# A change to a kernel

A Trainium2 kernel in raw Bass for eight cores. Each change is traced through the code before it is run; then its result is given, and at the end why.

## The inputs

From the reference program:

~~~python
D_MODEL = 1024
BATCH = 8
SEQ = 8192
DEPTH = 1
EPS = 1e-6
D_FF = 2816
A_WIDTH = 1024
A_GROUPS = 8
A_GROUP_DIM = A_WIDTH // A_GROUPS
A_CHUNK = 128
B_HEADS = 4
B_KEY_DIM = D_MODEL // 2
B_VAL_DIM = D_MODEL
B_HEAD_K = B_KEY_DIM // B_HEADS
B_HEAD_V = B_VAL_DIM // B_HEADS
B_GATE_RANK = 16
B_GATE_TAU = 16.0
B_CHUNK = 64
IN_SIZES = (A_WIDTH, A_WIDTH,
            B_KEY_DIM, B_KEY_DIM,
            B_VAL_DIM, B_VAL_DIM,
            B_GATE_RANK,
            2 * D_MODEL)
D_IN = sum(IN_SIZES)
kernel_name = "hybrid_gmlp_gla_macaron_block"
def setup_inputs(seed: int = 0) -> dict:
    key = jax.random.key(seed)
    ks = iter(jax.random.split(key, 32))
    L = DEPTH
    def w(shape, fan_in):
        return jax.random.normal(next(ks), shape, jnp.float32) * fan_in ** -0.5
    def gain(shape):
        return 1.0 + 0.1 * jax.random.normal(next(ks), shape, jnp.float32)
    def small(shape, scale):
        return scale * jax.random.normal(next(ks), shape, jnp.float32)
    return {
        "x": jax.random.normal(next(ks), (BATCH, SEQ, D_MODEL), jnp.float32),
        "ffn1_norm": gain((L, D_MODEL)),
        "ffn1_w_in": w((L, D_MODEL, 2 * D_FF), D_MODEL),
        "ffn1_w_out": w((L, D_FF, D_MODEL), D_FF),
        "mix_norm": gain((L, D_MODEL)),
        "w_in": w((L, D_MODEL, D_IN), D_MODEL),
        "b_gate": small((L, 2 * D_MODEL), 0.1),
        "a_ln_gain": gain((L, A_WIDTH)),
        "a_ln_bias": small((L, A_WIDTH), 0.02),
        "a_w_s": w((L, A_GROUPS, A_CHUNK, A_CHUNK), A_CHUNK),
        "a_b_s": gain((L, A_GROUPS, A_CHUNK)),
        "b_w_alpha": w((L, B_GATE_RANK, B_KEY_DIM), B_GATE_RANK),
        "b_b_alpha": small((L, B_KEY_DIM), 0.5),
        "b_head_norm": gain((L, B_HEADS, B_HEAD_V)),
        "w_proj_a": w((L, A_WIDTH, D_MODEL), A_WIDTH),
        "w_proj_b": w((L, B_VAL_DIM, D_MODEL), B_VAL_DIM),
        "w_o": w((L, D_MODEL, D_MODEL), D_MODEL),
        "ffn2_norm": gain((L, D_MODEL)),
        "ffn2_w_in": w((L, D_MODEL, 2 * D_FF), D_MODEL),
        "ffn2_w_out": w((L, D_FF, D_MODEL), D_FF),
        "final_norm": gain((D_MODEL,)),
    }
~~~

## The kernel

This version passes the check below. Parts that the changes do not touch are left out, as marked.

~~~python
import numpy as np
from contextlib import ExitStack
import concourse.bass as bass
import concourse.mybir as mybir
from concourse.bass_utils import run_bass_kernel_spmd
F32 = mybir.dt.float32
BF16 = mybir.dt.bfloat16
AF = mybir.ActivationFunctionType
ALU = mybir.AluOpType
AX = mybir.AxisListType
D = 1024
DFF = 2816
NF = DFF // 128
T = 512
SEQ = 8192
EPS = 1e-6
QSCALE = 128 ** -0.5
NRING = 4
PAD = 128
C_U, C_VA, C_Q, C_K, C_VB, C_R, C_ALR, C_G = 0, 1024, 2048, 2560, 3072, 4096, 5120, 5136
MW_NAMES = ["k", "q", "vb0", "vb1", "va0", "va1", "r0", "r1", "u0", "u1",
            "g0", "p0", "g1", "p1", "g2", "p2", "g3", "p3", "wo0", "wo1"]
MW = {n: i for i, n in enumerate(MW_NAMES)}
TAB_SET = {"exp": "natural_log_exp_and_others", "silu": "silu_and_others", "gelu": "gelu_and_others"}
SHARED = {
    "v_setup": ("zero", "negh", "smask_1", "wm", "ws_part", "nba", "tabA", "t_zero", "ident", "hgh"),
    "v_norm": ("sums_read", "rs_part", "rs_moved", "rs_sum", "rs_spread", "rstd"),
    "v_first": ("in_scaled", "in_gated", "row_a_scaled", "row_a_out"),
# ... lines 29 to 39 left out
    "t_end": ("end_mm", "end_sum"),
    "t_attn": ("sc_mm", "kv_mm", "o_mm", "kt_mm", "ss_mm"),
    "t_gate": ("g_mm", "pa_mm", "pb_mm"),
}
SEMAPHORE = {name: group for group, names in SHARED.items() for name in names}
class Signals:
    def __init__(self, nc, es, known):
        self.nc, self.es, self.known = nc, es, known
        self.sems, self.count, self.found = {}, {}, {}
    def sem(self, name):
        if name not in self.sems:
            self.sems[name] = self.es.enter_context(self.nc.semaphore(name))
            self.count[name] = 0
        return self.sems[name]
    def up(self, name, *key):
        group = SEMAPHORE.get(name, name)
        s = self.sem(group)
        self.count[group] += 1
        self.found[(name,) + key] = (group, self.count[group])
        return s, 1
    def dma(self, name, *key):
        s = self.sem(name)
        self.count[name] += 16
        self.found[(name,) + key] = (name, self.count[name])
        return s, 16
    def same(self, new, old):
        self.found[new] = self.found[old]
    def at(self, name, *key):
        if self.known is None:
            return self.sem("counting"), 1
        name, value = self.known[(name,) + key]
        return self.sem(name), value
    def put(self, key, what):
        self.found[key] = what
    def get(self, *key):
        return 0 if self.known is None else self.known[key]
def write_program(nc, es, S, n_pass):
    LAST = n_pass - 1
    def dram_in(name, shape):
        return nc.dram_tensor(name, list(shape), F32, kind="ExternalInput").ap()
# ... lines 80 to 94 left out
    y_d = nc.dram_tensor("y", [n_pass, 4, 128, 2 * T], F32, kind="ExternalOutput").ap()
    w_scr = {k: nc.dram_tensor("s_" + k, [v.shape[0], 128, v.shape[2] + PAD], BF16, kind="Internal").ap()
             for k, v in w_src.items()}
    rs_d = nc.dram_tensor("s_rs", [4, T], F32, kind="Internal").ap()
    def sb(name, shape, dt):
        return es.enter_context(nc.sbuf_tensor("sb_" + name, list(shape), dt))
    X = [sb(f"x{i}", (128, 8, T), F32) for i in range(3)]
    H = [sb(f"h{i}", (128, 8, T), BF16) for i in range(2)]
    Bt = sb("Bt", (128, NF, T), BF16)
    uT = sb("uT", (128, 8, T), BF16)
    mt = sb("mt", (128, 8, T), BF16)
    vbm = sb("vbm", (128, 8, 512), BF16)
    ogT = sb("ogT", (128, 8, T), BF16)
    kptm = sb("kptm", (128, 4, 4, 128), BF16)
    EE = sb("EE", (128, 8192), BF16)
    ring = sb("ring", (128, NRING, 4096), BF16)
# ... lines 111 to 122 left out
    ones_b = sb("ones_b", (128, 128), BF16)
    ident = sb("ident", (128, 128), BF16)
    smask = sb("smask", (128, T), BF16)
    cols = sb("cols", (128, 96), F32)
# ... lines 127 to 130 left out
    ps = [es.enter_context(nc.psum_tensor(f"ps{b}", [128, 512], F32)) for b in range(8)]
    CN = {"F1": 0, "MX": 8, "F2": 16, "FIN": 24}
    CN_BG, CN_HG, CN_LG, CN_LB, CN_BA = 32, 48, 64, 72, 80
# ... lines 134 to 139 left out
    def bn6(s):
        return small[:, 56 + 24 * s:68 + 24 * s]
    def mv(s):
        return small[:, 68 + 24 * s:70 + 24 * s]
# ... lines 144 to 146 left out
    def Gv(s, half):
        return Gf[:, s * 1024 + half * 512:s * 1024 + half * 512 + 512]
    def G2(s):
        return Gf[:, s * 1024:s * 1024 + 1024]
    def E1(h):
        return EEf[:, 1024 * h:1024 * h + 512]
    def E2(h):
        return EEf[:, 1024 * h + 512:1024 * h + 1024]
    def Sbf(s):
        return EE[:, 1024 * s:1024 * s + 1024]
    def scm(s):
        return EE[:, 4096 + 512 * s:4096 + 512 * s + 512]
    def Gt(t):
        return Gf[:, 512 * t:512 * t + 512]
    def rh(h):
        return EEf[:, 2048 + 512 * h:2048 + 512 * h + 512]
    def sp_t(m):
        return EEf[:, 512 * (m % 4):512 * (m % 4) + 512]
    def qo(h):
        return mt[:, h, :]
    def kp(h):
        return mt[:, 4 + h, :]
    def tok(s):
        return slice(s * 128, (s + 1) * 128)
    Td = {"uT": uT[:], "mt": mt[:], "vbm": vbm[:],
          "ogT": ogT[:],
          "kptm": kptm[:].rearrange("p h s n -> p h (s n)"),
          "EE": EE[:].rearrange("p (c n) -> p c n", c=16)}
    hid = {0: [Bt[:, c, :] for c in range(NF)],
           1: [Td[n][:, c, :] for n, k in (("uT", 8), ("mt", 8), ("vbm", 6)) for c in range(k)],
           2: [Td["vbm"][:, 6, :], Td["vbm"][:, 7, :]] + [Td["ogT"][:, c, :] for c in range(8)] +
              [Td["kptm"][:, c, :] for c in range(4)] + [Td["EE"][:, 8 + c, :] for c in range(8)]}
    Hx = [H[0][:], H[1][:], EE[:, 0:4096].rearrange("p (c n) -> p c n", c=8)]
    mtf, vbmf = mt[:].rearrange("p c n -> p (c n)").bitcast(F32), vbm[:].rearrange("p c n -> p (c n)").bitcast(F32)
    first = [[EEf[:, 1024 * q:1024 * q + 1024] for q in range(4)],
             [Gf[:, 1536 + 1024 * q:2560 + 1024 * q] for q in range(4)],
# ... lines 183 to 200 left out
    def slot_of(u):
        return place[u] % NRING
    def wview(u, k, n):
        return ring[:, slot_of(u), 0:k * n].rearrange("p (k n) -> p k n", k=k)
    def buf(x):
        return x % 3
    def tensor_program(e):
        held = [None] * 8
        turn = [0]
        def bank(mm, key, freed):
            b = turn[0] % 8
            turn[0] += 1
            if held[b]:
                e.wait_ge(*S.at(*held[b]))
            held[b] = freed
            S.put(("bank", mm) + key, b)
            return b
        def weights(u):
            e.wait_ge(*S.at("w_in", *u))
            return wview(u, NF, 128) if u[1] in ("f1o", "f2o") else wview(u, 8, 512)
        def unit_done(u, mm, *key):
            S.same(("unit",) + u, (mm,) + key)
        def rows(out, W, cs, rhs, n=8):
            ins = None
            for kc in range(n):
                ins = e.matmul(out, W[:, kc, cs], rhs(kc), start=kc == 0, stop=kc == n - 1)
            return ins
        def col(i):
            return slice(i * 128, i * 128 + 128)
        def first_unit(blk, j):
            u = ("F1A", "f1i", j)
            W = wview(u, 8, 512)
# ... lines 233 to 252 left out
        def in_unit(blk, j):
            u = ("F1A", "f1i", j)
            W = weights(u) if j > 2 else wview(u, 8, 512)
# ... lines 256 to 266 left out
        def row_a(m, blk):
            u = ("F1A", "f1o", m)
            W = weights(u)
            b = bank("row_a", (blk, m), ("row_a_out", blk, m))
            for kc in range(NF):
                if m == 0 and kc in (0, 14, 18, 20, 21):
                    e.wait_ge(*S.at("in_gated", blk, {0: 13, 14: 17, 18: 19, 20: 20, 21: 21}[kc]))
                ins = e.matmul(ps[b][:], W[:, kc, :], hid[blk][kc], start=kc == 0, stop=kc == NF - 1)
            ins.then_inc(*S.up("row_a", blk, m))
            unit_done(u, "row_a", blk, m)
        def ws_sums(part):
            for half in range(2):
                b = bank("ws_sum", (part, half), ("tabA", part))
                e.wait_ge(*S.at("ws_part", part))
                ins = e.matmul(ps[b][:], ones_b[:], ws_part[:, half * 512:half * 512 + 512])
            ins.then_inc(*S.up("ws_sum", part))
        def decay_alr(blk, hi):
            b = bank("alr_mm", (blk,), ("alr4", blk))
            e.wait_ge(*S.at("norm_h", "MX", blk, 7))
            for kc in range(8):
                j = kc % 4
                ins = e.matmul(ps[b][32 * j:32 * j + 32, :], walr[:, kc, :], H[hi][:, kc, :],
                               start=kc < 4, stop=kc >= 4, tile_position=(0, 32 * j))
            ins.then_inc(*S.up("alr_mm", blk))
        def decay_heads(blk, heads):
            bs = {h: bank("dec_mm", (blk, h), ("dec_exp", blk, h)) for h in heads}
            e.wait_ge(*S.at("alr", blk))
            for h in heads:
                rw = slice(32 * h, 32 * h + 32)
                ins = e.matmul(ps[bs[h]][:], wal4[rw, h * 128:h * 128 + 128], alr[rw, :], tile_position=(32 * h, 0))
                ins.then_inc(*S.up("dec_mm", blk, h))
        def scores(p, s):
            b = bank("sc_mm", (p, s), ("scm", p, s))
            e.wait_ge(*S.at("k_dec", p, 3))
            e.wait_ge(*S.at("q_dec", p, 3))
            for h in range(4):
                ins = e.matmul(ps[b][:, col(h)], kp(h)[:, tok(s)], qo(h)[:, tok(s)])
            ins.then_inc(*S.up("sc_mm", p, s))
        def k_transposed(p, s):
            b = bank("kt_mm", (p, s), ("kt", p, s))
            e.wait_ge(*S.at("k_dec", p, 3))
            if p == 0:
                e.wait_ge(*S.at("ident"))
            for h in range(4):
                ins = e.transpose(ps[b][:].bitcast(BF16)[:, 128 * h:128 * h + 128], kp(h)[:, tok(s)], ident[:])
            ins.then_inc(*S.up("kt_mm", p, s))
        def kv(p, s):
            e.wait_ge(*S.at("kt", p, s))
            for hp in range(2):
                b = bank("kv_mm", (p, s, hp), ("t_new", p, s, 2 * hp + 1))
                e.wait_ge(*S.at("vb", p, s, hp))
                for h in (2 * hp, 2 * hp + 1):
                    o = (h % 2) * 256
                    ins = e.matmul(ps[b][:, o:o + 256], kptm[:, h, s, :], vbm[:, 2 * s + hp, o:o + 256])
                ins.then_inc(*S.up("kv_mm", p, s, hp))
        def tok_pair(p, hi, s, names, mm, freed):
            for half in range(2):
                u = (p, "mw", MW[names[half]])
                b = bank(mm, (p, s, half), (freed, p, s, half))
                W = weights(u)
                for kc in range(8):
                    ins = e.matmul(ps[b][:], H[hi][:, kc, tok(s)], W[:, kc, :], start=kc == 0, stop=kc == 7)
                ins.then_inc(*S.up(mm, p, s, half))
                unit_done(u, mm, p, s, half)
        def attn_out(p, t):
            h, vh = divmod(t, 2)
            o = (h % 2) * 256 + vh * 128
            b = bank("o_mm", (p, t), ("og", p, t))
            for s in range(4):
                if t == 0:
                    e.wait_ge(*S.at("scm", p, s))
                    e.wait_ge(*S.at("sbf", p, s, 3))
                e.matmul(ps[b][:, tok(s)], vbm[:, 2 * s + h // 2, o:o + 128], scm(s)[:, col(h)], start=True, stop=False)
                ins = e.matmul(ps[b][:, tok(s)], Sbf(s)[:, 128 * t:128 * t + 128], qo(h)[:, tok(s)], start=False,
                               stop=True)
            ins.then_inc(*S.up("o_mm", p, t))
        def head_sums(p):
            b = bank("ss_mm", (p,), ("ss_ln", p))
            for vh in range(2):
                for h in range(4):
                    e.wait_ge(*S.at("o_sq", p, 2 * h + vh))
                    ins = e.matmul(ps[b][32 * h:32 * h + 32, :], ones_b[:, 0:32], ogT[:, 2 * h + vh, :],
                                   start=vh == 0, stop=vh == 1, tile_position=(0, 32 * h))
            ins.then_inc(*S.up("ss_mm", p))
        def mixer(p, hi):
            uk, uq = (p, "mw", MW["k"]), (p, "mw", MW["q"])
            W = weights(uk)
            for h in range(4):
                b = bank("k_mm", (p, h), ("k_dec", p, h))
                for kc in range(8):
                    if h == 0:
                        e.wait_ge(*S.at("norm_h", "MX", p, kc))
                    ins = e.matmul(ps[b][:], W[:, kc, col(h)], H[hi][:, kc, :], start=kc == 0, stop=kc == 7)
                ins.then_inc(*S.up("k_mm", p, h))
            unit_done(uk, "k_mm", p, 3)
            W = weights(uq)
            for h in range(4):
                b = bank("q_mm", (p, h), ("q_dec", p, h))
                rows(ps[b][:], W, col(h), lambda kc: H[hi][:, kc, :]).then_inc(*S.up("q_mm", p, h))
            unit_done(uq, "q_mm", p, 3)
            tok_pair(p, hi, 0, ("vb0", "vb1"), "vb_mm", "vb")
            scores(p, 0)
            k_transposed(p, 0)
            scores(p, 1)
            k_transposed(p, 1)
            tok_pair(p, hi, 1, ("vb0", "vb1"), "vb_mm", "vb")
            k_transposed(p, 2)
            kv(p, 0)
            scores(p, 2)
            k_transposed(p, 3)
            tok_pair(p, hi, 2, ("vb0", "vb1"), "vb_mm", "vb")
            kv(p, 1)
            scores(p, 3)
            tok_pair(p, hi, 3, ("vb0", "vb1"), "vb_mm", "vb")
            kv(p, 2)
            tok_pair(p, hi, 0, ("va0", "va1"), "va_mm", "va")
            kv(p, 3)
            for s in range(1, 4):
                tok_pair(p, hi, s, ("va0", "va1"), "va_mm", "va")
            for t in range(8):
                attn_out(p, t)
                u = (p, "mw", MW[f"r{t // 4}"])
                W = weights(u)
                b = bank("r_mm", (p, t), ("r_gated", p, t))
                rows(ps[b][:], W, col(t % 4), lambda kc: H[hi][:, kc, :]).then_inc(*S.up("r_mm", p, t))
                unit_done(u, "r_mm", p, t)
            head_sums(p)
            for m in range(8):
                u = (p, "mw", MW[f"u{m // 4}"])
                W = weights(u)
                b = bank("sp_mm", (p, m), ("sp", p, m))
                e.wait_ge(*S.at("ln", p, 3))
                for s in range(4):
                    ins = e.matmul(ps[b][:, tok(s)], uT[:, m, tok(s)], WsTm[:, m, :])
                ins.then_inc(*S.up("sp_mm", p, m))
                b = bank("u_mm", (p, m), ("u_gelu", p, m))
                rows(ps[b][:], W, col(m % 4), lambda kc: H[hi][:, kc, :]).then_inc(*S.up("u_mm", p, m))
                unit_done(u, "u_mm", p, m)
            for m in range(8):
                j, jj = divmod(m, 2)
                ug, up_ = (p, "mw", MW[f"g{j}"]), (p, "mw", MW[f"p{j}"])
                W = weights(ug)
                for br in range(2):
                    b = bank("g_mm", (p, m, br), ("g_tanh", p, m, br))
                    rows(ps[b][:], W, col(2 * br + jj), lambda kc: H[hi][:, kc, :]).then_inc(*S.up("g_mm", p, m, br))
                unit_done(ug, "g_mm", p, m, 1)
                W = weights(up_)
# ... lines 414 to 426 left out
                if p == 0 and 3 <= m:
                    decay(1, 1, m - 3)
        def decay(blk, hi, i):
            if i == 0:
                decay_alr(blk, hi)
            elif blk == 1:
                decay_heads(blk, (i - 1,))
            elif i == 1:
                decay_heads(blk, range(4))
        def mix_out(p):
            for m in range(8):
                u = (p, "mw", MW[f"wo{m // 4}"])
                W = weights(u)
                b = bank("wo_mm", (p, m), ("x_mix", p, m))
                for kc in range(8):
                    if m == 0 and kc in (0, 6, 7) or m == 1 and kc == 0:
                        e.wait_ge(*S.at("merged", p, {0: 5, 6: 6, 7: 7}[kc]))
                    ins = e.matmul(ps[b][:], W[:, kc, col(m % 4)], mt[:, kc, :], start=kc == 0, stop=kc == 7)
                ins.then_inc(*S.up("wo_mm", p, m))
                unit_done(u, "wo_mm", p, m)
        def ffn_in(f, blk, hi, tag, kind, cs):
            for c in cs:
                j, jj = divmod(c, 2)
                u = (tag, kind, j)
                W = weights(u)
                if c == 0:
                    e.wait_ge(*S.at("norm_h", f, blk, 7))
                b = bank("fa_mm", (f, blk, c), ("silu", f, blk, c))
                rows(ps[b][:], W, col(jj), lambda kc: H[hi][:, kc, :]).then_inc(*S.up("fa_mm", f, blk, c))
                b = bank("fb_mm", (f, blk, c), ("gated", f, blk, c))
                rows(ps[b][:], W, col(2 + jj), lambda kc: H[hi][:, kc, :]).then_inc(*S.up("fb_mm", f, blk, c))
                unit_done(u, "fb_mm", f, blk, c)
        def ffn_row(f, blk, tag, kind, m):
            u = (tag, kind, m)
            W = weights(u)
            b = bank("row_mm", (f, blk, m), ("x_ffn", f, blk, m))
            for kc in range(NF):
                if m == 0 and kc in (0, 14, 18, 20, 21):
                    e.wait_ge(*S.at("gated", f, blk, {0: 13, 14: 17, 18: 19, 20: 20, 21: 21}[kc]))
                ins = e.matmul(ps[b][:], W[:, kc, :], Bt[:, kc, :], start=kc == 0, stop=kc == NF - 1)
            ins.then_inc(*S.up("row_mm", f, blk, m))
            unit_done(u, "row_mm", f, blk, m)
        def ffn_out(f, blk, tag, kind, dec=None):
            for m in range(8):
                ffn_row(f, blk, tag, kind, m)
                if dec and 1 <= m <= 5:
                    decay(dec[0], dec[1], m - 1)
# ... lines 474 to 506 left out
        for p in range(n_pass):
# ... lines 508 to 524 left out
            else:
# ... lines 526 to 532 left out
                for half in range(2):
                    tk = slice(half * 256, half * 256 + 256)
                    for m in range(4, 8):
                        u = ("END", "f2o", m)
                        W = weights(u)
# ... lines 538 to 544 left out
    def scalar_program(e):
        e.dma_start(out=cols[:], in_=cols_d).then_inc(*S.dma("c_cols"))
        table = [None]
        turn = [0]
        def tables(*names):
            if table[0] not in names:
                table[0] = names[0]
                e.preload_act_table_set(TAB_SET[names[0]])
        taken = [None] * 4
        def temp(what, key, freed):
            i = turn[0] % 4
            turn[0] += 1
            if taken[i]:
                e.wait_ge(*S.at(*taken[i]))
            taken[i] = freed
            S.put(("ta", what) + key, i)
            return ta[:, i, :]
# ... lines 562 to 571 left out
            if c > 2:
                e.wait_ge(*S.at("sq_add", kind, blk, c - 2))
            e.activation(out=tq[:, c % 2, :], in_=x[:, c, :], func=AF.Square).then_inc(
                *S.up("square", kind, blk, c))
        def silu_a(blk, c):
            tables("silu")
            i = S.get("tp", blk, c)
            e.wait_ge(*S.at("in_scaled", blk, c))
            e.activation(out=ta[:, i, :], in_=ta[:, i, :], func=AF.Silu).then_inc(*S.up("in_silu", blk, c))
        def decay_head(blk, h):
            t = temp("dec", (blk, h), ("scan", blk, h))
            tables("exp")
            e.wait_ge(*S.at("dec_mm", blk, h))
            e.activation(out=t, in_=ps[S.get("bank", "dec_mm", blk, h)][:], func=AF.Exp, scale=-1.0,
                         bias=nba[:, h:h + 1]).then_inc(*S.up("dec_exp", blk, h))
            e.wait_ge(*S.at("dec_exp", blk, h))
            e.activation(out=t, in_=t, func=AF.Ln, bias=one_c).then_inc(*S.up("dec_ln", blk, h))
        def decay_exp(blk, h):
            tables("exp")
            e.wait_ge(*S.at("scan", blk, h))
            e.activation(out=E1(h), in_=E2(h), func=AF.Exp, scale=-1.0 / 16.0).then_inc(*S.up("e1", blk, h))
            e.wait_ge(*S.at("e1", blk, h))
            e.activation(out=E2(h), in_=E2(h), func=AF.Exp, scale=1.0 / 16.0).then_inc(*S.up("e2", blk, h))
        def vb(p, s, half):
            e.wait_ge(*S.at("vb_mm", p, s, half))
            e.copy(out=vbm[:, 2 * s + half, :], in_=ps[S.get("bank", "vb_mm", p, s, half)][:]).then_inc(
                *S.up("vb", p, s, half))
        def k_copy(p, s):
            e.wait_ge(*S.at("kt_mm", p, s))
            e.copy(out=kptm[:, :, s, :], in_=ps[S.get("bank", "kt_mm", p, s)][:].bitcast(BF16)[:, 0:512].rearrange(
                "p (h n) -> p h n", h=4)).then_inc(*S.up("kt", p, s))
        def state(p, s):
            for h in range(4):
                e.wait_ge(*S.at("t_new", p, s, h))
                e.activation(out=Sbf(s + 1)[:, 256 * h:256 * h + 256], in_=Tst[:, h, :], func=AF.Copy,
                             scale=dcol[:, 4 * h + s:4 * h + s + 1]).then_inc(*S.up("sbf", p, s + 1, h))
        def va(p, s, half):
            tables("gelu")
            e.wait_ge(*S.at("va_mm", p, s, half))
            e.activation(out=Gv(s, half), in_=ps[S.get("bank", "va_mm", p, s, half)][:], func=AF.Gelu).then_inc(
                *S.up("va", p, s, half))
        def o_square(p, t):
            e.wait_ge(*S.at("o_mm", p, t))
            e.activation(out=ogT[:, t, :], in_=ps[S.get("bank", "o_mm", p, t)][:], func=AF.Square).then_inc(
                *S.up("o_sq", p, t))
        def head_scale(p):
            tables("exp")
            e.wait_ge(*S.at("ss_mm", p))
            if p > 2:
                e.wait_ge(*S.at("rh", p - 1))
            elif p:
                e.wait_ge(*S.at("rh_v", p - 1))
            e.activation(out=rs[:], in_=ps[S.get("bank", "ss_mm", p)][:], func=AF.Ln, bias=eps_c,
                         scale=1.0 / 256.0).then_inc(*S.up("ss_ln", p))
            e.wait_ge(*S.at("ss_ln", p))
            e.activation(out=rs[:], in_=rs[:], func=AF.Exp, scale=-0.5).then_inc(*S.up("ss_rs", p))
            e.wait_ge(*S.at("ss_rs", p))
            if p < 2:
                return
            e.dma_start(out=rs_d, in_=rs[0:128:32, :]).then_inc(*S.dma("rs_out", p))
        def head_copy(p, h):
            for q in range(2):
                ins = e.copy(out=rh(h)[32 * q:32 * q + 32, :], in_=rs[32 * h:32 * h + 32, :])
            ins.then_inc(*S.up("rh_s", p, h))
        def head_spread(p):
            e.wait_ge(*S.at("rs_out", p))
            e.dma_start(out=EEf[:, 2048:4096], in_=rs_d.rearrange("h n -> (h n)").partition_broadcast(128)).then_inc(
                *S.dma("rh", p))
        def r_tanh(p, t):
            tile = temp("r", (p, t), ("og", p, t))
            tables("gelu", "silu")
            e.wait_ge(*S.at("r_mm", p, t))
            e.activation(out=tile, in_=ps[S.get("bank", "r_mm", p, t)][:], func=AF.Tanh, scale=0.5).then_inc(
                *S.up("r_tanh", p, t))
        def u_gelu(p, m):
            t = temp("u", (p, m), ("u", p, m))
            tables("gelu")
            e.wait_ge(*S.at("u_mm", p, m))
            e.activation(out=t, in_=ps[S.get("bank", "u_mm", p, m)][:], func=AF.Gelu).then_inc(*S.up("u_gelu", p, m))
        def g_tanh(p, m, br):
            t = temp("g", (p, m, br), ("merged", p, m))
            tables("gelu", "silu")
            e.wait_ge(*S.at("g_mm", p, m, br))
            e.activation(out=t, in_=ps[S.get("bank", "g_mm", p, m, br)][:], func=AF.Tanh,
                         bias=bgh[:, 8 * br + m:8 * br + m + 1], scale=0.5).then_inc(*S.up("g_tanh", p, m, br))
        def silu(f, blk, c):
            t = temp("f", (f, blk, c), ("gated", f, blk, c))
            tables("silu")
            e.wait_ge(*S.at("fa_mm", f, blk, c))
            e.activation(out=t, in_=ps[S.get("bank", "fa_mm", f, blk, c)][:], func=AF.Silu).then_inc(
                *S.up("silu", f, blk, c))
        def norm_squares(kind, blk):
            for c in range(8):
                if kind == "F1":
                    ready = (f"x{buf(blk)}{c // 2}", blk)
                elif kind == "MX":
                    ready = ("row_a_out", blk, c) if blk < 3 else ("x_ffn", "F1", blk, c)
                elif kind == "F2":
                    ready = ("x_mix", blk, c)
                else:
                    ready = ("x_ffn", "F2", blk, c)
                square(kind, blk, c, ready)
                yield
        def cast_piece(j, q):
            e.wait_ge(*S.at(f"wf{j}{q}"))
            e.copy(out=ring[:, j, 1024 * q:1024 * q + 1024], in_=first[j][q]).then_inc(*S.up("w_cast_s", j, q))
            S.same(("w_cast", j, q), ("w_cast_s", j, q))
        for c in range(8):
# ... lines 680 to 690 left out
        def square_1(c):
            e.wait_ge(*S.at(f"x1{c // 2}", 1))
            e.activation(out=uT[:, c, :], in_=X[1][:, c, :], func=AF.Square).then_inc(*S.up("sq1", c))
# ... lines 694 to 710 left out
        silu_a(0, 3)
        for q in range(4):
            cast_piece(2, q)
        for c in range(3, 8):
            square("F1A", 2, c, (f"x2{c // 2}", 2))
        for blk, j in [(1, 1), (0, 2), (2, 0), (2, 1), (1, 2), (2, 2)] + \
                [(blk, j) for j in range(3, 11) for blk in range(3)]:
            silu_a(blk, 2 * j)
            silu_a(blk, 2 * j + 1)
        for c in range(8):
            square("MX", 0, c, ("row_a_out", 0, c))
        taken[:] = [("row_a_out", 2, 7)] * 2 + [("row_a_out", 2, 4)] * 2
        turn[0] = 2
        for h in range(4):
            decay_head(0, h)
        for h in range(4):
            decay_exp(0, h)
        for p in range(n_pass):
            early, last = p < 2, p == LAST
            fill = norm_squares("MX", 1) if p == 0 else norm_squares("F2", 0) if p == 1 else iter(())
            next(fill, None)
            next(fill, None)
            if p > 0:
                e.wait_ge(*S.at("t_scaled", p - 1, 3))
            else:
                e.wait_ge(*S.at("t_zero"))
            e.wait_ge(*S.at("q_dec", p, 0))
            e.copy(out=Sbf(0), in_=Tst[:].rearrange("p h n -> p (h n)")).then_inc(*S.up("sbf", p, 0, 3))
            vb(p, 0, 0)
            vb(p, 0, 1)
            k_copy(p, 0)
            k_copy(p, 1)
            next(fill, None)
            next(fill, None)
            vb(p, 1, 0)
            vb(p, 1, 1)
            k_copy(p, 2)
            k_copy(p, 3)
            next(fill, None)
            next(fill, None)
            state(p, 0)
            vb(p, 2, 0)
            vb(p, 2, 1)
            next(fill, None)
            next(fill, None)
            state(p, 1)
            vb(p, 3, 0)
            vb(p, 3, 1)
            state(p, 2)
            for s in range(4):
                va(p, s, 0)
                va(p, s, 1)
            for t in range(8):
                o_square(p, t)
                r_tanh(p, t)
            head_scale(p)
            if p >= 2:
                fill = norm_squares("F1", p + 1) if not last else norm_squares("F2", p - 1)
            for m in range(8):
                if early and m < 4:
                    head_copy(p, m)
                u_gelu(p, m)
                if not early and m == 0:
                    head_spread(p)
            for m in range(8):
# ... lines 776 to 842 left out
    def vector_program(e):
# ... lines 844 to 846 left out
        def step(n=1):
            for _ in range(n):
                next(fill[0], None)
        def flush():
            for _ in fill[0]:
                pass
        def sq_add(kind, blk, c):
            e.wait_ge(*S.at("square", kind, blk, c))
            if c > 1:
                e.wait_ge(*S.at("sq_add", kind, blk, c - 1))
            e.tensor_tensor(out=acc[:], in0=acc[:], in1=tq[:, c % 2, :], op=ALU.add).then_inc(
                *S.up("sq_add", kind, blk, c))
        def sums_to_pool(kind, blk, t):
            n = norms[0]
            norms[0] += 1
            R = rq[:, 0:64]
# ... lines 863 to 874 left out
        def scale_from_pool(kind, blk, t):
            e.wait_ge(*S.at("rs_pow", kind, blk))
            for q in range(1, 4):
                ins = e.tensor_copy(out=rq[32 * q:32 * q + 32, 64:80], in_=rq[0:32, 64:80])
            ins.then_inc(*S.up("rs_spread", kind, blk))
            e.wait_ge(*S.at("rs_spread", kind, blk))
            e.transpose(out=t.rearrange("p (t n) -> p t n", t=16),
                        in_=rq[:, 64:80].unsqueeze(2).to_broadcast([128, 16, 32])).then_inc(*S.up("rstd", kind, blk))
        def norm(kind, blk, hi=None):
            x = X[buf(blk)]
            for c in range(1, 8):
# ... lines 886 to 894 left out
            for c in range(8):
                dst = x[:, c, :] if hi is None else H[hi][:, c, :]
                e.scalar_tensor_tensor(out=dst, in0=x[:, c, :], scalar=cols[:, CN[kind] + c:CN[kind] + c + 1],
                                       in1=rstd[:], op0=ALU.mult, op1=ALU.mult).then_inc(*S.up("norm_h", kind, blk, c))
                if hi is not None or c % 2:
                    yield
        def raw_h(blk, c, arrived):
            e.wait_ge(*S.at(*arrived))
            e.tensor_scalar(out=Hx[blk][:, c, :], in0=X[blk][:, c, :], scalar1=cols[:, c:c + 1], scalar2=None,
                            op0=ALU.mult).then_inc(*S.up("raw_h", blk, c))
        def cast_piece(j, q):
            e.wait_ge(*S.at(f"wf{j}{q}"))
            e.tensor_copy(out=ring[:, j, 1024 * q:1024 * q + 1024], in_=first[j][q]).then_inc(*S.up("w_cast", j, q))
        def in_scale(blk, c):
            i = tp[0] % 4
            tp[0] += 1
            S.put(("tp", blk, c), i)
            e.wait_ge(*S.at("in_a", blk, c))
            e.tensor_tensor(out=ta[:, i, :], in0=ps[S.get("bank", "in_a", blk, c)][:], in1=rs0[blk],
                            op=ALU.mult).then_inc(*S.up("in_scaled", blk, c))
        def in_gate(blk, c):
            if blk == 2 and c == 0:
                e.wait_ge(*S.at("w_cast_s", 2, 3))
            elif blk == 0 and c == 6:
                e.wait_ge(*S.at("w_cast", 1, 3))
            e.wait_ge(*S.at("in_silu", blk, c))
            e.wait_ge(*S.at("in_b", blk, c))
            e.tensor_tensor(out=hid[blk][c], in0=ps[S.get("bank", "in_b", blk, c)][:],
                            in1=ta[:, S.get("tp", blk, c), :], op=ALU.mult).then_inc(*S.up("in_gated", blk, c))
        def row_a(m, blk):
            i = tp[0] % (4 if m < 5 else 2)
            tp[0] += 1
            e.wait_ge(*S.at("row_a", blk, m))
            e.tensor_tensor(out=ta[:, i, :], in0=ps[S.get("bank", "row_a", blk, m)][:], in1=rs0[blk],
                            op=ALU.mult).then_inc(*S.up("row_a_scaled", blk, m))
            e.wait_ge(*S.at("row_a_scaled", blk, m))
            e.scalar_tensor_tensor(out=X[blk][:, m, :], in0=ta[:, i, :], scalar=0.5, in1=X[blk][:, m, :],
                                   op0=ALU.mult, op1=ALU.add).then_inc(*S.up("row_a_out", blk, m))
        def alr_copy(blk):
            e.wait_ge(*S.at("alr_mm", blk))
            e.tensor_copy(out=alr4, in_=ps[S.get("bank", "alr_mm", blk)][:]).then_inc(*S.up("alr4", blk))
# ... lines 936 to 946 left out
        def scan(blk, h):
            e.wait_ge(*S.at("dec_ln", blk, h))
            e.tensor_tensor_scan(out=E2(h), data0=smask[:], data1=ta[:, S.get("ta", "dec", blk, h), :], initial=0.0,
                                 op0=ALU.mult, op1=ALU.add).then_inc(*S.up("scan", blk, h))
        def chunk_decay(blk, h):
            e.wait_ge(*S.at("e1", blk, h))
            e.tensor_copy(out=dcol[:, 4 * h:4 * h + 4],
                          in_=E1(h).rearrange("p (s n) -> p s n", s=4)[:, :, 127]).then_inc(*S.up("dcol", blk, h))
        def x_row(done, mm, mmkey, dst):
            e.wait_ge(*S.at(mm, *mmkey))
            e.scalar_tensor_tensor(out=dst, in0=ps[S.get("bank", mm, *mmkey)][:], scalar=0.5, in1=dst,
                                   op0=ALU.mult, op1=ALU.add).then_inc(*S.up(*done))
        def gated(f, blk, c):
            e.wait_ge(*S.at("silu", f, blk, c))
            e.wait_ge(*S.at("fb_mm", f, blk, c))
            e.tensor_tensor(out=Bt[:, c, :], in0=ps[S.get("bank", "fb_mm", f, blk, c)][:],
                            in1=ta[:, S.get("ta", "f", f, blk, c), :], op=ALU.mult).then_inc(
                                *S.up("gated", f, blk, c))
        def score_mask(p, s):
            e.wait_ge(*S.at("sc_mm", p, s))
            e.tensor_tensor(out=scm(s).rearrange("p (h n) -> p h n", h=4),
                            in0=ps[S.get("bank", "sc_mm", p, s)][:].rearrange("p (h n) -> p h n", h=4),
                            in1=mask1[:].unsqueeze(1).to_broadcast([128, 4, 128]), op=ALU.mult).then_inc(
                                *S.up("scm", p, s))
        def state(p, s):
            for h in range(4):
                if h % 2 == 0:
                    e.wait_ge(*S.at("kv_mm", p, s, h // 2))
                e.wait_ge(*S.at("sbf", p, s, h if s else 3))
                sc = 1.0 if s == 0 else dcol[:, 4 * h + s - 1:4 * h + s]
                o = (h % 2) * 256
                e.scalar_tensor_tensor(out=Tst[:, h, :], in0=Tst[:, h, :], scalar=sc,
                                       in1=ps[S.get("bank", "kv_mm", p, s, h // 2)][:, o:o + 256],
                                       op0=ALU.mult, op1=ALU.add).then_inc(*S.up("t_new", p, s, h))
        def ln_stats(p, s):
            for half in range(2):
                e.wait_ge(*S.at("va", p, s, half))
                ins = e.bn_stats(out=bn6(s)[:, 6 * half:6 * half + 6], in_=Gv(s, half))
            ins.then_inc(*S.up("bn", p, s))
            e.wait_ge(*S.at("bn", p, s))
            e.bn_aggr(out=mv(s), in_=bn6(s)).then_inc(*S.up("mv", p, s))
        def ln_apply(p, s):
            e.wait_ge(*S.at("ln_pow", p, s))
            e.tensor_scalar(out=uT[:, :, tok(s)], in0=G2(s).rearrange("p (g n) -> p g n", g=8),
                            scalar1=mv(s)[:, 0:1], scalar2=mv(s)[:, 1:2], op0=ALU.subtract,
                            op1=ALU.mult).then_inc(*S.up("ln", p, s))
        def r_gated(p, t):
            tile = ta[:, S.get("ta", "r", p, t), :]
            e.wait_ge(*S.at("r_tanh", p, t))
            e.scalar_tensor_tensor(out=tile, in0=tile, scalar=1.0, in1=ps[S.get("bank", "r_mm", p, t)][:], op0=ALU.add,
                                   op1=ALU.mult).then_inc(*S.up("r_gated", p, t))
            e.wait_ge(*S.at("r_gated", p, t))
            e.wait_ge(*S.at("o_sq", p, t))
            e.wait_ge(*S.at("ln", p, t // 2))
            e.tensor_tensor(out=Gt(t), in0=ps[S.get("bank", "o_mm", p, t)][:], in1=tile, op=ALU.mult).then_inc(
                *S.up("og", p, t))
        def head_copies(p):
            e.wait_ge(*S.at("ss_rs", p))
            for h in range(4):
                for q in range(2, 4):
                    ins = e.tensor_copy(out=rh(h)[32 * q:32 * q + 32, :], in_=rs[32 * h:32 * h + 32, :])
            ins.then_inc(*S.up("rh_v", p))
        def o_scaled(p, t):
            if p < 2:
                e.wait_ge(*S.at("rh_s", p, t // 2))
                e.wait_ge(*S.at("rh_v", p))
            else:
                e.wait_ge(*S.at("rh", p))
            e.wait_ge(*S.at("og", p, t))
            e.scalar_tensor_tensor(out=ogT[:, t, :], in0=Gt(t), scalar=hgh[:, t:t + 1], in1=rh(t // 2),
                                   op0=ALU.mult, op1=ALU.mult).then_inc(*S.up("og_t", p, t))
        def spatial(p, m):
            e.wait_ge(*S.at("sp_mm", p, m))
            e.scalar_tensor_tensor(out=sp_t(m).rearrange("p (s n) -> p s n", s=4),
                                   in0=ps[S.get("bank", "sp_mm", p, m)][:].rearrange("p (s n) -> p s n", s=4),
                                   scalar=cols[:, CN_LG + m:CN_LG + m + 1],
                                   in1=tabA[:, m, :].unsqueeze(1).to_broadcast([128, 4, 128]),
                                   op0=ALU.mult, op1=ALU.add).then_inc(*S.up("sp", p, m))
        def u_gated(p, m):
            e.wait_ge(*S.at("u_gelu", p, m))
            e.wait_ge(*S.at("sp", p, m))
            e.tensor_tensor(out=uT[:, m, :], in0=ta[:, S.get("ta", "u", p, m), :], in1=sp_t(m),
                            op=ALU.mult).then_inc(*S.up("u", p, m))
        def branch(p, m, br):
            name, mm = ("pa", "pa_mm") if br == 0 else ("pb", "pb_mm")
            t = ta[:, S.get("ta", "g", p, m, br), :]
            e.wait_ge(*S.at("g_tanh", p, m, br))
            e.wait_ge(*S.at(mm, p, m))
            e.scalar_tensor_tensor(out=t, in0=t, scalar=1.0, in1=ps[S.get("bank", mm, p, m)][:], op0=ALU.add,
                                   op1=ALU.mult).then_inc(*S.up(name, p, m))
        def merge(p, m):
            e.wait_ge(*S.at("pa", p, m))
            e.wait_ge(*S.at("pb", p, m))
            e.tensor_tensor(out=mt[:, m, :], in0=ta[:, S.get("ta", "g", p, m, 0), :],
                            in1=ta[:, S.get("ta", "g", p, m, 1), :], op=ALU.add).then_inc(*S.up("merged", p, m))
        def mix_rows(p):
            for m in range(8):
                x_row(("x_mix", p, m), "wo_mm", (p, m), X[buf(p)][:, m, :])
                step()
# ... lines 1046 to 1086 left out
        def constants():
# ... lines 1088 to 1095 left out
            e.tensor_copy(out=mask1[:], in_=u_st)
            e.tensor_copy(out=ident[:, 0:1], in_=u_st[:, 0:1])
            e.tensor_tensor(out=ident[:, 1:128], in0=u_st[:, 1:128], in1=u_st[:, 0:127], op=ALU.subtract).then_inc(
                *S.up("ident"))
            e.tensor_scalar(out=hgh, in0=cols[:, CN_HG:CN_HG + 8], scalar1=0.5, scalar2=None, op0=ALU.mult).then_inc(
                *S.up("hgh"))
# ... lines 1102 to 1139 left out
        for m in (5, 6, 7):
            row_a(m, 0)
            sq_add("MX", 0, m)
        def rest(kind, blk, hi):
            x = X[buf(blk)]
            sums_to_pool(kind, blk, rstd[:])
            yield
            scale_from_pool(kind, blk, rstd[:])
            e.wait_ge(*S.at("rstd", kind, blk))
            yield
            for c in range(8):
                e.scalar_tensor_tensor(out=H[hi][:, c, :], in0=x[:, c, :],
                                       scalar=cols[:, CN[kind] + c:CN[kind] + c + 1], in1=rstd[:], op0=ALU.mult,
                                       op1=ALU.mult).then_inc(*S.up("norm_h", kind, blk, c))
            yield
# ... lines 1155 to 1171 left out
        for p in range(n_pass):
# ... lines 1173 to 1177 left out
            for h in range(4):
                e.wait_ge(*S.at("k_mm", p, h))
                e.wait_ge(*S.at("e2", p, h))
                e.tensor_tensor(out=kp(h), in0=ps[S.get("bank", "k_mm", p, h)][:], in1=E2(h), op=ALU.mult).then_inc(
                    *S.up("k_dec", p, h))
                if not early:
                    step()
# ... lines 1185 to 1188 left out
                e.scalar_tensor_tensor(out=qo(h), in0=ps[S.get("bank", "q_mm", p, h)][:], scalar=QSCALE, in1=E1(h),
                                       op0=ALU.mult, op1=ALU.mult).then_inc(*S.up("q_dec", p, h))
# ... lines 1191 to 1308 left out
                e.scalar_tensor_tensor(out=x[:, m, tk], in0=ps[S.get("bank", "end_mm", half, m)][:, 0:256], scalar=0.5,
                                       in1=x[:, m, tk], op0=ALU.mult, op1=ALU.add).then_inc(*S.up("x_end", half, m))
# ... lines 1311 to 1333 left out
    def gpsimd_program(e):
        convs = [("mw", j) for j in range(20)] + [("f2i", j) for j in range(11)] + [("f2o", j) for j in range(8)]
        made = [0]
        def convert(n, *after):
            for _ in range(n):
# ... lines 1339 to 1347 left out
                ins = e.dma_start(out=w_scr[kind][j][:, 0:w], in_=w_src[kind][j])
                ins.then_inc(*S.dma(f"cv{i % 8}", i))
                S.same(("cv", kind, j), (f"cv{i % 8}", i))
        def cast_load(i):
            u = units[i]
            n = w_src[u[1]].shape[-1]
            s = i % NRING
            if i >= NRING:
                e.wait_ge(*S.at("unit", *units[i - NRING]))
                e.wait_ge(*S.at("kept", *units[i - NRING]))
            e.dma_start(out=ring[:, s, 0:n], in_=w_src[u[1]][u[2]]).then_inc(*S.dma(f"wc{s}", i))
            S.same(("w_in",) + u, (f"wc{s}", i))
        def row_scale(kind, blk):
            r = rq[0:32, 64:80]
            e.wait_ge(*S.at("rs_sum", kind, blk))
            e.tensor_scalar(out=r, in0=r, scalar1=1.0 / D, scalar2=EPS, op0=ALU.mult, op1=ALU.add).then_inc(
                *S.up("rs_mean", kind, blk))
            e.wait_ge(*S.at("rs_mean", kind, blk))
            e.tensor_tensor(out=r, in0=r, in1=negh[0:32, :], op=ALU.pow).then_inc(*S.up("rs_pow", kind, blk))
        def inv_sqrt(ap, add, n, ready, done):
            e.wait_ge(*S.at(*ready))
            e.tensor_scalar(out=ap, in0=ap, scalar1=add, scalar2=None, op0=ALU.add).then_inc(*S.up("var_eps", *done))
            e.wait_ge(*S.at("var_eps", *done))
            e.tensor_tensor(out=ap, in0=ap, in1=negh[:, 0:n], op=ALU.pow).then_inc(*S.up(*done))
# ... lines 1372 to 1388 left out
        for p in range(n_pass):
            early, last = p < 2, p == LAST
            if early:
                convert(1, "vb_mm", p, 1, 1)
                if p == 0:
                    row_scale("MX", 1)
# ... lines 1395 to 1426 left out
    def sync_program(e):
        at_ = [0]
        def keep(i):
            u = units[i]
            n = w_src[u[1]].shape[-1]
            if i < 3:
                e.wait_ge(*S.at("w_cast", i, 3))
            else:
                e.wait_ge(*S.at("w_in", *u))
            e.dma_start(out=w_scr[u[1]][u[2]][:, 0:n], in_=ring[:, i % NRING, 0:n]).then_inc(
                *S.dma(f"ws{i % NRING}", i))
            S.same(("kept",) + u, (f"ws{i % NRING}", i))
        seen = set()
        def load_to(*upto):
            while at_[0] <= place[upto]:
# ... lines 1442 to 1455 left out
                e.dma_start(out=ring[:, i % NRING, 0:n], in_=w_scr[u[1]][u[2]][:, 0:n]).then_inc(
                    *S.dma(f"w{i % NRING}", i))
                S.same(("w_in",) + u, (f"w{i % NRING}", i))
        def load_x(blk):
            for q in range(4):
                if blk > 2:
                    e.wait_ge(*S.at(f"y{buf(blk)}{q}", blk - 3))
                e.dma_start(out=X[buf(blk)][:, 2 * q:2 * q + 2, :].rearrange("p c n -> p (c n)"),
                            in_=x_d[blk, q]).then_inc(*S.dma(f"x{buf(blk)}{q}", blk))
                S.same((f"x{buf(blk)}{q}", blk), (f"x{buf(blk)}{q}", blk))
        def store_y(blk):
            for q in range(4):
                e.wait_ge(*S.at("norm_h", "FIN", blk, 2 * q + 1))
                e.dma_start(out=y_d[blk, q], in_=X[buf(blk)][:, 2 * q:2 * q + 2, :].rearrange("p c n -> p (c n)")
                            ).then_inc(*S.dma(f"y{buf(blk)}{q}", blk))
        def load_first(j, q):
            e.dma_start(out=first[j][q], in_=wf_d[j, q]).then_inc(*S.dma(f"wf{j}{q}"))
        def load_pair(blk, q):
            e.dma_start(out=X[blk][:, 2 * q:2 * q + 2, :].rearrange("p c n -> p (c n)"), in_=x_d[blk, q]).then_inc(
                *S.dma(f"x{blk}{q}", blk))
        for c in range(2):
            e.dma_start(out=X[0][:, c, :], in_=x_d[0, 0, :, c * T:c * T + T]).then_inc(*S.dma(f"x00{'ab'[c]}"))
            e.dma_start(out=first[0][0][:, 512 * c:512 * c + 512], in_=wf_d[0, 0, :, 512 * c:512 * c + 512]).then_inc(
                *S.dma(f"wf00{'ab'[c]}"))
        for q in range(1, 4):
            load_pair(0, q)
# ... lines 1482 to 1488 left out
        for q in range(4):
            load_first(2, q)
        e.dma_start(out=tabA[:].rearrange("p g n -> p (g n)"), in_=bs_d).then_inc(*S.dma("c_bs"))
        e.dma_start(out=u_st, in_=umask_d).then_inc(*S.dma("c_umask"))
        e.dma_start(out=walr_st, in_=walr_d).then_inc(*S.dma("c_walr"))
        e.dma_start(out=wal_st, in_=wal_d).then_inc(*S.dma("c_wal"))
        for i in range(3):
            keep(i)
        e.wait_ge(*S.at("sq_add", "F1A", 2, 7))
        e.dma_start(out=wm, in_=wst_d).then_inc(*S.dma("c_wst"))
        for i in range(3, 14):
            keep(i)
        for i in range(14, 19):
            keep(i)
        at_[0] = 19
        load_to(0, "mw", MW["vb1"])
        hp = 0
        for p in range(n_pass):
# ... lines 1507 to 1514 left out
            if p < LAST:
                load_to(p + 1, "mw", MW["vb1"])
        load_to(LAST, "f2o", 7)
        load_to("END", "f2i", 3)
        store_y(LAST - 1)
        load_to("END", "f2o", 7)
        for half in range(2):
            tk = slice(half * 256, half * 256 + 256)
            for q in range(4):
                e.wait_ge(*S.at("end_h", half, 2 * q + 1))
                e.dma_start(out=y_d[LAST, q].rearrange("p (c n) -> p c n", c=2)[:, :, tk],
                            in_=X[buf(LAST)][:, 2 * q:2 * q + 2, tk]).then_inc(*S.dma(f"yl{half}{q}"))
        for blk in range(LAST - 3, LAST):
            for q in range(4):
# ... lines 1529 to 1538 left out
def build_nc(n_tok=SEQ):
    assert n_tok % T == 0 and n_tok // T >= 4
    known = None
    for _ in range(2):
        nc = bass.Bass("TRN2", target_bir_lowering=False)
        with ExitStack() as es:
            S = Signals(nc, es, known)
            write_program(nc, es, S, n_tok // T)
        known = S.found
    return nc
def _colmat(v):
    v = np.asarray(v, np.float32).reshape(-1, 128)
    return v.T
def _tiles(w, cols):
    w = w[:, cols]
    k = w.shape[0] // 128
    return w.reshape(k, 128, -1).transpose(1, 0, 2).reshape(128, -1)
def make_in_maps(inputs, n_tok=SEQ, n_cores=8):
# ... lines 1557 to 1575 left out
    def ffn_in(w):
        return np.stack([_tiles(w, np.r_[256 * j:256 * j + 256, DFF + 256 * j:DFF + 256 * j + 256])
                         for j in range(11)])
    def ffn_out(w):
        return np.stack([_tiles(w, np.r_[128 * m:128 * m + 128]) for m in range(8)])
    win = f("w_in")[0]
    wpa, wpb, wo = f("w_proj_a")[0], f("w_proj_b")[0], f("w_o")[0]
    starts = {"u0": C_U, "u1": C_U + 512, "va0": C_VA, "va1": C_VA + 512, "q": C_Q, "k": C_K,
              "vb0": C_VB, "vb1": C_VB + 512, "r0": C_R, "r1": C_R + 512}
    mix = []
    for name in MW_NAMES:
# ... lines 1587 to 1619 left out
def unpack(ys, n_tok=SEQ):
    n_pass = n_tok // T
    return np.stack([np.asarray(y, np.float32).reshape(n_pass, 4, 128, 2, T).transpose(0, 4, 1, 3, 2)
                     .reshape(n_tok, D) for y in ys], axis=0)
_NC_CACHE = {}
def kernel(**inputs):
    n_tok = SEQ
    if n_tok not in _NC_CACHE:
        _NC_CACHE[n_tok] = build_nc(n_tok)
    nc = _NC_CACHE[n_tok]
    in_maps = make_in_maps(inputs, n_tok, 8)
    res = run_bass_kernel_spmd(nc, in_maps, core_ids=list(range(8)))
    return unpack([r["y"] for r in res.results], n_tok)
~~~

## The check

Each version is built for the chip and then run in the instruction-level simulator with its race detector on. The run must end, and the outputs must be finite and agree with the reference within bounds. A version can fail by a data race, a semaphore race, a deadlock, NaN or inf, wrong values, a read of memory that it has not written, or a refusal by the build. The simulator fills memory that was never written with NaN and refuses most reads of bytes that still belong to an earlier tile. The race detector takes semaphore waits and drains, with what follows from them, as order. Queue order serves between TensorE's matmuls and transposes, except in the row-tile case below; on another engine it does not order a compute instruction's write after an earlier compute instruction's read, whatever the distance. It also counts as data races, when nothing orders them, two engines on one PSUM bank and 32-partition quadrant, reads included; two matmuls from different row tiles of one tiling mode into one bank and quadrant; and two Pool instructions in which different Q7 cores both read or both write the same 16 partitions, the cores being counted from each operand's start partition. A wait on an engine's compute instruction covers its earlier compute instructions. Most reads of SBUF or PSUM bytes last written under another tensor's name are refused, padding included.

## Change 1, to the kernel above

~~~diff
--- before.py
+++ after.py
@@ -302,16 +302,8 @@
             for h in range(4):
                 ins = e.matmul(ps[b][:, col(h)], kp(h)[:, tok(s)], qo(h)[:, tok(s)])
             ins.then_inc(*S.up("sc_mm", p, s))
-        def k_transposed(p, s):
-            b = bank("kt_mm", (p, s), ("kt", p, s))
-            e.wait_ge(*S.at("k_dec", p, 3))
-            if p == 0:
-                e.wait_ge(*S.at("ident"))
-            for h in range(4):
-                ins = e.transpose(ps[b][:].bitcast(BF16)[:, 128 * h:128 * h + 128], kp(h)[:, tok(s)], ident[:])
-            ins.then_inc(*S.up("kt_mm", p, s))
         def kv(p, s):
-            e.wait_ge(*S.at("kt", p, s))
+            e.wait_ge(*S.at("kt", p))
             for hp in range(2):
                 b = bank("kv_mm", (p, s, hp), ("t_new", p, s, 2 * hp + 1))
                 e.wait_ge(*S.at("vb", p, s, hp))
@@ -366,18 +358,14 @@
             unit_done(uq, "q_mm", p, 3)
             tok_pair(p, hi, 0, ("vb0", "vb1"), "vb_mm", "vb")
             scores(p, 0)
-            k_transposed(p, 0)
             scores(p, 1)
-            k_transposed(p, 1)
             tok_pair(p, hi, 1, ("vb0", "vb1"), "vb_mm", "vb")
-            k_transposed(p, 2)
+            scores(p, 2)
+            tok_pair(p, hi, 2, ("vb0", "vb1"), "vb_mm", "vb")
             kv(p, 0)
-            scores(p, 2)
-            k_transposed(p, 3)
-            tok_pair(p, hi, 2, ("vb0", "vb1"), "vb_mm", "vb")
-            kv(p, 1)
             scores(p, 3)
             tok_pair(p, hi, 3, ("vb0", "vb1"), "vb_mm", "vb")
+            kv(p, 1)
             kv(p, 2)
             tok_pair(p, hi, 0, ("va0", "va1"), "va_mm", "va")
             kv(p, 3)
@@ -596,10 +584,10 @@
             e.wait_ge(*S.at("vb_mm", p, s, half))
             e.copy(out=vbm[:, 2 * s + half, :], in_=ps[S.get("bank", "vb_mm", p, s, half)][:]).then_inc(
                 *S.up("vb", p, s, half))
-        def k_copy(p, s):
-            e.wait_ge(*S.at("kt_mm", p, s))
-            e.copy(out=kptm[:, :, s, :], in_=ps[S.get("bank", "kt_mm", p, s)][:].bitcast(BF16)[:, 0:512].rearrange(
-                "p (h n) -> p h n", h=4)).then_inc(*S.up("kt", p, s))
+        def keys_turned(p):
+            e.wait_ge(*S.at("k_dec", p, 3))
+            e.dma_start(out=kptm[:].rearrange("p h s n -> p (h s) n"), in_=mt[:, 4:8, :].rearrange("p h n -> p (h n)"),
+                        transpose=True).then_inc(*S.dma("kt", p))
         def state(p, s):
             for h in range(4):
                 e.wait_ge(*S.at("t_new", p, s, h))
@@ -735,17 +723,14 @@
             else:
                 e.wait_ge(*S.at("t_zero"))
             e.wait_ge(*S.at("q_dec", p, 0))
+            keys_turned(p)
             e.copy(out=Sbf(0), in_=Tst[:].rearrange("p h n -> p (h n)")).then_inc(*S.up("sbf", p, 0, 3))
             vb(p, 0, 0)
             vb(p, 0, 1)
-            k_copy(p, 0)
-            k_copy(p, 1)
             next(fill, None)
             next(fill, None)
             vb(p, 1, 0)
             vb(p, 1, 1)
-            k_copy(p, 2)
-            k_copy(p, 3)
             next(fill, None)
             next(fill, None)
             state(p, 0)
~~~

### Trace

1. The diff by hunk.
 - Tensor: `k_transposed` goes (one PSUM bank per s, signal `kt_mm`, waits on `k_dec` and `ident`). `kv` now waits on `("kt", p)` in place of `("kt", p, s)`.
 - `mixer`: the four transposes go. `scores(p, 2)` moves ahead of `kv(p, 0)`, and `kv(p, 1)` moves behind the fourth vb pair.
 - Scalar: `k_copy` becomes `keys_turned(p)`, one transposing DMA from `mt[:, 4:8, :]` to `kptm`, semaphore `kt`, +16.
 - Scalar pass loop: `keys_turned(p)` is added after the `q_dec` wait, and four `k_copy` calls go.

2. Shapes. `kptm` is (128, 4, 4, 128) bf16; merging h and s gives [128, 16, 128]. The source, chunks 4 to 7 of `mt`, is [128, 2048] bf16. Column h·512 + s·128 + t is block 4h+s, token t. The old form put `kp(h)[:, tok(s)]` transposed at `kptm[:, h, s, :]`, so kptm[t, h, s, d] = mt[d, 4+h, 128s+t]. With 128-column blocks, out[t, c, d] = in[d, 128c+t] and c = 4h+s gives exactly that. First block: c=0 is h=0, s=0; middle: c=6 is h=1, s=2; last: c=15 is h=3, s=3. The one alternative would be a different numbering of the 2048 transposed rows over [128, 16]; the printed lines do not fix the builder's convention, so a small risk stays.

3. Legality. The issuing queue is ACT. The Trainium skill's DMA page gives a hardware transpose to SP or ACT only, with an SBUF destination, 2-byte elements, a partition count that is a multiple of 16 and 32-byte alignment. bf16, 128 partitions and an SBUF destination agree. The source offset within `mt` is 4·512·2 = 4096 bytes. `kptm` starts at its tensor base, whose address is the allocator's. No accumulate or cast is asked for. Legal as far as the lines show.

4. Does a second transposing stream run beside it? The same page warns that two such streams in flight corrupt both outputs silently. The printed `dma_start` calls on sync and gpsimd carry no `transpose`, and vector's `e.transpose` is an engine instruction. The only stream is ACT's, and the printed lines hold no remote write. Ordinary weight loads and conversions beside it need nothing. Closed.

5. Are the source bytes ready? `keys_turned` waits on `k_dec` (p, 3). Vector writes `kp(0)` to `kp(3)` in order, each with an increment, and a wait on the last covers the earlier three. The ACT queue issues the DMA after that wait. Closed by `e.wait_ge(*S.at("k_dec", p, 3))`.

6. Can `kptm` still be in use when the DMA writes it?
 - p=0: chunks 10 to 13 of `hid[2]` lie in `kptm`. They are written by vector's `in_gate` and read by tensor's `row_a(m, 2)`. `k_dec(0, 3)` waits on `k_mm(0, 3)`, which follows those matmuls on the tensor engine, and it follows the `in_gate` writes on vector. Both are covered.
 - p≥1: ACT first waits on `t_scaled` (p-1, 3). Independently, `k_dec(p, 3)` waits on `k_mm(p, 3)`, which comes after `kv(p-1, 3)` on the tensor engine. At p=1, p=7 and p=15 the same chain holds.

7. Can `mt` be overwritten during the DMA's read? The next writer of chunks 4 to 7 is `merge(p, m)` on vector. Vector's `state(p, 0)` has waited on `kv_mm(p, 0, 0)` by then, which tensor issues after waiting on `("kt", p)`, the full 16 of that DMA. The read is finished before any merge.

8. Semaphore values. `S.dma("kt", p)` raises the count 16, 32, ..., 256 for p = 0 to 15 and records `("kt", p)`. Tensor waits for 16(p+1). Can two of these DMAs be in flight together and fill each other's count? By step 6, issue p follows `kv(p-1, 3)`, which already waited for 16p. So one is in flight at a time. `kt` is named by neither the printed part of `SHARED` nor a printed group; if a left-out group holds `kt`, `dma` bypasses it and the recorded name is still `kt`. A left-out reader of `("kt", p, s)` cannot be excluded, and none is printed.

9. Banks. Per pass, numbered from k: k 0-3, q 4-7, vb0 8-9, sc0 10, sc1 11, vb1 12-13, sc2 14, vb2 15-16, kv0 17-18, sc3 19, vb3 20-21, kv1 22-23, kv2 24-25, va0 26-27, kv3 28-29. Modulo 8, kv0 takes the banks of vb0's second half and of sc0, freed by `vb(p, 0, 1)` and `scm(p, 0)`. sc3 takes that of sc1. vb3 takes those of vb1. kv1 takes those of sc2 and vb2's first half. kv2 takes those of vb2's second half and kv0's first. Every reuse waits on the old bank's last reader through `held`, so no bank conflict arises.

10. Deadlock. ACT runs vb0, vb1, `state(0)`, vb2, `state(1)`, vb3, `state(2)`.
 - `state(0)` needs kv0, which needs `kt`, vb0 and scm0: all ahead.
 - kv1 sits behind vb3's matmuls, whose banks need only vb1. Its own banks need scm2 and `vb(p, 2, 0)`; the latter follows `state(0)`, which depends on kv0 only.
 - `state(1)` needs kv1, and vb3's copies follow it; kv3 needs vb3, and kv2 needs vb2. No cycle.
 - Vector's order of `score_mask` and `state` is left out. If it keeps the former tensor order (mask 0, 1, state 0, mask 2, state 1, mask 3), mask 2 finds sc2 early and state 1 finds kv1 after sc3, with sc3 needing only scm1. Mask 3 ahead of state 1 works as well.
 - ACT's new wait on `k_dec` (p, 3): its `e2` came from ACT earlier, and `k_mm` needs nothing from later in ACT's pass. It is met.

11. Waits lost with the removed blocks. Tensor's `k_dec` wait stands in `scores`, ahead of everything in `kv`. The `ident` wait guarded only the identity operand, no longer read. ACT's `kt_mm` waits ordered its `kptm` write, and step 6 replaces that. Did they also cover Sbf writes? `Sbf(0)` overlays E1(0), read by `q_dec(p, 0)`, which is waited for. `Sbf(1)` to `Sbf(3)` overlay E2(0), E1(1) and E2(1); `state` waits on `t_new`, from vector after the decay reads. Attention still waits on `sbf` itself, and `vb` is waited for in `kv`.

12. Weighing. No fault is found. The riskiest new access is the DMA's write of `kptm` over bytes that earlier matmuls read; `k_dec(p, 3)` behind `k_mm(p, 3)` closes it, and the kv reads wait for all 16. Left over are the builder's block convention for a 3-D transpose output and unseen lines. The forecast is a pass.

Verdict before the run: it passes the check (chance of passing: 79 in 100).

### Result

The version passed the check.

## Why change 1 passed

A near version deadlocked:

~~~text
DeadlockException: Deadlock detected!
simulate(): machine quiescent with 5 timeline(s) still parked — deadlock:
  Core 0: DVE waits for PE, PE waits for DVE.
  Core 0: DVE is stuck at I-44097 (EventSemaphore, just before kernel.py:963): t_attn (Sem124) is 7 and must be >= 8. PE I-2161 (Matmult, kernel.py:312) would add 1, but comes 3 instructions after I-2158, where PE is stuck; 328 more instructions would add to it.
  Core 0: PE is stuck at I-2158 (EventSemaphore, just before kernel.py:312): scm (Sem127) is 3 and must be >= 4. DVE I-44103 (TensorTensor, kernel.py:952) would add 1, but comes 6 instructions after I-44097, where DVE is stuck; 60 more instructions would add to it.
[cut]
~~~

From that version to this one:

~~~diff
--- before.py
+++ after.py
@@ -362,7 +362,7 @@
             tok_pair(p, hi, 1, ("vb0", "vb1"), "vb_mm", "vb")
             scores(p, 2)
-            scores(p, 3)
             tok_pair(p, hi, 2, ("vb0", "vb1"), "vb_mm", "vb")
             kv(p, 0)
+            scores(p, 3)
             tok_pair(p, hi, 3, ("vb0", "vb1"), "vb_mm", "vb")
             kv(p, 1)
~~~

The place most easily broken is the turn order of the PSUM banks. `b = turn[0] % 8` hands them out in tensor program order, and `e.wait_ge(*S.at(*held[b]))` waits for the reader of the allocation eight earlier.

In the near version, counted from the first k bank, `scores(p, 3)` is allocation 15 and `kv(p, 1)` is 22 and 23. The second half of `kv(p, 1)` therefore waits for `scm` (p, 3). The message shows both sides in pass 0. PE is stuck just before that matmul with `scm` at 3, needing 4. DVE is stuck with `t_attn` at 7, needing 8: four score increments, two from `kv(p, 0)` and one from the first half of `kv(p, 1)`. Its fourth mask, the TensorTensor I-44103, comes six instructions later. So the vector queue runs `state(p, 1)` ahead of that mask.

With `scores(p, 3)` behind `kv(p, 0)` it becomes allocation 19, and 15 is vb2's first half. `kv(p, 1)` then waits for `scm` (p, 2) and `vb` (p, 2, 0), neither of which needs `kv(p, 1)`. The bank of allocation 19 returns at 27, in va0, behind `kv(p, 1)`. The rule comes from the code; the vector order comes from the message.

The trace in hindsight. Steps 9 and 10 decided it: recounted, `kv(p, 1)` at 22 and 23 takes the banks of 14 (sc2) and 15 (vb2's first half), as written. Step 10 rested on a left-out vector order; the near version's message supports its first order, mask 3 after `state(p, 1)`. Step 9 stopped before va0 and kv3: 27 waits for `scm` (p, 3) and 28 and 29 for vb3, all reachable.

Step 6 relied on unprinted tensor order in pass 0. The printed `taken[:]` line also ties the decay of pass 0 to `row_a_out` of block 2.

The result settles, in the simulator, step 2's block convention and step 8's doubt about a leftover `("kt", p, s)` reader. A chip run is not run.

To carry over. When matmul groups are removed or reordered under a rotating bank counter, recount every allocation modulo the bank count, and check that the reader which frees each reused bank does not sit, on its own queue, behind a wait for the group taking that bank.
